# A change to a kernel

A Trainium2 kernel in raw Bass. Each change is traced through the code before it is run; then its result is given, and at the end why.

## The inputs

From the reference program:

~~~python
D_MODEL = 1024
BATCH = 1
SEQ = 256
DEPTH = 2
CHUNK = 64
N_MIXERS = 2
LRU_WIDTH = D_MODEL
LRU_BLOCKS = 8
LRU_BLOCK = LRU_WIDTH // LRU_BLOCKS
CONV_WIDTH = 4
LRU_C = 8.0
FOX_HEADS = 16
FOX_HEAD_DIM = D_MODEL // FOX_HEADS
Q_BLOCK = 2 * CHUNK
D_FF = 7 * D_MODEL // 2
N_EXPERTS = 8
TOP_K = 2
RMS_EPS = 1e-6
N_LRU = (DEPTH + 1) // 2
N_FOX = DEPTH // 2
N_DENSE = (DEPTH + 1) // 2
N_MOE = DEPTH // 2
kernel_name = "hybrid_rglru_fox_moe_trunk"
_drawn_inputs = setup_inputs
def setup_inputs(seed: int = 0) -> dict:
    key = jax.random.key(seed)
    ks = jax.random.split(key, 24)
    f32 = jnp.float32
    nrm = lambda k, shape, s: jax.random.normal(k, shape, f32) * s
    D = D_MODEL
    u = jax.random.uniform(ks[8], (N_LRU, LRU_WIDTH), f32, minval=0.9, maxval=0.999)
    a0 = u ** (1.0 / LRU_C)
    log_lambda = jnp.log(a0) - jnp.log1p(-a0)
    return {
        "x": nrm(ks[0], (BATCH, SEQ, D), 1.0),
        "norm_mix": 1.0 + nrm(ks[1], (DEPTH, D), 0.01),
        "norm_ffn": 1.0 + nrm(ks[2], (DEPTH, D), 0.01),
        "lru_w_in": nrm(ks[3], (N_LRU, D, 2 * LRU_WIDTH), D ** -0.5),
        "lru_conv_w": nrm(ks[4], (N_LRU, CONV_WIDTH, LRU_WIDTH), CONV_WIDTH ** -0.5),
        "lru_conv_b": nrm(ks[5], (N_LRU, LRU_WIDTH), 0.01),
        "lru_w_a": nrm(ks[6], (N_LRU, LRU_BLOCKS, LRU_BLOCK, LRU_BLOCK), LRU_BLOCK ** -0.5),
        "lru_b_a": nrm(ks[7], (N_LRU, LRU_WIDTH), 0.01),
        "lru_w_x": nrm(ks[9], (N_LRU, LRU_BLOCKS, LRU_BLOCK, LRU_BLOCK), LRU_BLOCK ** -0.5),
        "lru_b_x": nrm(ks[10], (N_LRU, LRU_WIDTH), 0.01),
        "lru_log_lambda": log_lambda,
        "lru_w_out": nrm(ks[11], (N_LRU, LRU_WIDTH, D), LRU_WIDTH ** -0.5),
        "fox_w_in": nrm(ks[12], (N_FOX, D, 4 * D + FOX_HEADS), D ** -0.5),
        "fox_b_f": jax.random.uniform(ks[13], (N_FOX, FOX_HEADS), f32, minval=1.0, maxval=6.0),
        "fox_q_gain": 1.0 + nrm(ks[14], (N_FOX, FOX_HEAD_DIM), 0.01),
        "fox_k_gain": 1.0 + nrm(ks[15], (N_FOX, FOX_HEAD_DIM), 0.01),
        "fox_w_out": nrm(ks[16], (N_FOX, D, D), D ** -0.5),
        "ffn_w_gate": nrm(ks[17], (N_DENSE, D, D_FF), D ** -0.5),
        "ffn_w_up": nrm(ks[18], (N_DENSE, D, D_FF), D ** -0.5),
        "ffn_w_down": nrm(ks[19], (N_DENSE, D_FF, D), D_FF ** -0.5),
        "moe_router": nrm(ks[20], (N_MOE, D, N_EXPERTS), D ** -0.5),
        "moe_w_gate": nrm(ks[21], (N_MOE, N_EXPERTS, D, D_FF), D ** -0.5),
        "moe_w_up": nrm(ks[22], (N_MOE, N_EXPERTS, D, D_FF), D ** -0.5),
        "moe_w_down": nrm(ks[23], (N_MOE, N_EXPERTS, D_FF, D), D_FF ** -0.5),
    }
def setup_inputs(seed=0):
    import zlib
    import numpy as np
    out = dict(_drawn_inputs(seed))
    spreads = {}
    factors = {'lru_b_a': 8.0, 'lru_b_x': 4.031, 'fox_q_gain': 4.012, 'fox_k_gain': 4.042}
    for name, (base, spread) in spreads.items():
        noise = np.random.default_rng([zlib.crc32(name.encode()), seed]).standard_normal(out[name].shape)
        drawn = base * np.exp(spread * noise) if base else spread * noise
        out[name] = __import__('jax').numpy.asarray(drawn.astype(out[name].dtype))
    for name, factor in factors.items():
        out[name] = (out[name] * factor).astype(out[name].dtype)
    return out
~~~

## The kernel

This version passes the check below. Parts that the changes do not touch are left out, as marked.

~~~python
from contextlib import ExitStack
import concourse.bass as bass
from concourse import mybir
P = 128
D = 1024
KT = D // P
T = 256
TT = T // P
F = 3584
CW = 512
UK = 4
FC = F // CW
H = 16
HD = D // H
E = 8
# ... lines 16 to 23 left out
FFN_UNITS = FC * 6
# ... lines 25 to 29 left out
PAIR_UNITS = 2 * FFN_UNITS
# ... lines 31 to 39 left out
AX_X = mybir.AxisListType.X
def base(c):
    return 0 if c == 0 else 4 + 6 * (c - 1)
def down(c):
    return base(c + 1) + 4 if c < FC - 1 else FFN_UNITS - 2
# ... lines 45 to 62 stand in the diff
        steps = range(PAIR_U[p])
        stage("G", p, steps)
        if p:
            stage("D", p - 1, range(0, 2))
# ... lines 67 to 73 stand in the diff
HEAVY = [i for i, unit in enumerate(TABLE) if unit[0] == 0]
def at(count, per, i):
    return count if i is None else i * per + count
# ... lines 77 to 82 left out
class Group:
    def __init__(self, i, ahead=0):
        self.i, self.ahead, self.m0 = i, ahead, N_MOE + ahead * PAIR_UNITS
    def units(self, n):
        return at(self.m0 + n, PAIR_UNITS, self.i)
    def nth(self, n, per=1):
        return at(per * self.ahead + n, per, self.i)
    def twice(self, n):
        return at(2 * self.ahead + n, 2, self.i)
    def col(self, later=0):
        return at(2 * (self.ahead + later), 2, self.i)
    def unit(self, kind, job, p, n):
        return PLACE[kind, job, p, n % PAIR_U[p]]
    def landed(self, i):
        per = PER_SLOT[slot(i)]
        return at(16 * (LANDED[i] + self.ahead * per), 16 * per, self.i)
    def split(self, n):
# ... lines 100 to 106 stand in the diff
NC = 2 * E
def hybrid_trunk(nc, x, norm_mix, norm_ffn, lru_w_in, lru_conv_w, lru_conv_b, lru_w_a, lru_b_a, lru_w_x, lru_b_x,
                 lru_log_lambda, lru_w_out, fox_w_in, fox_b_f, fox_q_gain, fox_k_gain, fox_w_out, ffn_w_gate,
                 ffn_w_up, ffn_w_down, moe_router, moe_w_gate, moe_w_up, moe_w_down, out):
    with ExitStack() as ctx:
        def sem(name):
            return ctx.enter_context(nc.semaphore(name))
        def sb(name, shape, dt=F32, where=None):
            return (where or ctx).enter_context(nc.sbuf_tensor(name, shape, dt))
        ps = ctx.enter_context(nc.psum_tensor("ps", [P, 8, CW], F32))
# ... lines 117 to 122 left out
        whi = sb("whi", [P, HR, UK * CW], F32R)
        X = sb("X", [P, TT, D])
        with ExitStack() as r3:
# ... lines 126 to 131 stand in the diff
        junk = rows3[:, TT * D:]
        hT_hi = sb("hT_hi", [P, KT, T], F32R)
        hT_lo = sb("hT_lo", [P, KT, T], F32R)
        ident = sb("ident", [P, P])
        ident_r = sb("ident_r", [P, P], F32R)
        upper = sb("upper", [P, P])
        ones = sb("ones", [P, P])
        mask = sb("mask", [P, T])
        mask_r = sb("mask_r", [P, T], F32R)
# ... lines 141 to 149 left out
        rstd = sb("rstd", [P, 8])
        mhalf = sb("mhalf", [P, H])
        PAR_CONVW, PAR_CONVB, PAR_BA, PAR_BX, PAR_LAM, PAR_MIX, PAR_FFN = 0, 32, 40, 48, 56, 64, 80
        GAIN = [PAR_MIX, PAR_FFN, PAR_MIX + KT, PAR_FFN + KT]
# ... lines 154 to 165 left out
        ids = sb("ids", [P, NC + 1], I32)
# ... lines 167 to 183 left out
        with ExitStack() as a3:
# ... lines 185 to 187 left out
            kT = sb("kT", [P, KT, T], where=a3)
            sg = [sb(s, [P, TT, CW], where=a3) for s in ("sg_a", "sg_b")]
# ... lines 190 to 197 stand in the diff
            sb("aT_home", [P, 4 * D], where=a4)
            hn_hi = sb("hn_hi", [P, TT, D], F32R, where=a4)
            hn_lo = sb("hn_lo", [P, TT, D], F32R, where=a4)
            with ExitStack() as g4:
                gb = sb("gb", [P, D], where=g4)
            gt = sb("gt", [P, 2 * CW], where=a4)
            gl = sb("gl", [P, CW], where=a4)
            S = sb("S", [P, TT, 2 * P], F32R, where=a4)
            ST = sb("ST", [P, 2, T], F32R, where=a4)
            tk = sb("tk", [P, 12, TT, E], where=a4)
# ... lines 208 to 211 left out
            vals = sb("vals", [P, 6, E], where=a4)
# ... lines 213 to 215 left out
            cols = sb("cols", [P, 2 * TT, 2], where=a4)
            weight = sb("weight", [P, 2], where=a4)
# ... lines 218 to 220 left out
        xg_hi, xg_lo = (h[:, 0:D].rearrange("p (k s) -> p k s", s=P) for h in (hTf_hi, hTf_lo))
        y_hi = (hTf_hi[:, D:2 * D], yl_hi[:])
        y_lo = (hTf_lo[:, D:2 * D], yl_lo[:])
# ... lines 224 to 234 left out
        lo_done = sem("lo_done")
        used = sem("used")
        x_in, par_in, wax_in, small_in, gb_in = (sem(s) for s in ("x_in", "par_in", "wax_in", "small_in", "gb_in"))
        consts, pow_done, gx_done = sem("consts"), sem("pow_done"), sem("gx_done")
        par_T, xn_T, gate_r, gate_i, f_mm, f_cum, f_T, qk_T, scored, probs_T, pv_done, o_T, routed, slotted = (
# ... lines 240 to 244 left out
        f_silu, f_ahi, squared, f_exp, fT_hi_done, qk_done, v_done, g_sig, exped, pT_done, o_hi, w_exp, hn_hi_done = (
            sem(s) for s in ("f_silu", "f_ahi", "squared", "f_exp", "fT_hi_done", "qk_done", "v_done", "g_sig",
                             "exped", "pT_done", "o_hi", "w_exp", "hn_hi_done"))
        chain, par_done, ms_done, xn_done, h_lo, conv_done, lam_neg, lam_done, small_lo, m2_done, z_done, z_lo = (
            sem(s) for s in ("chain", "par_done", "ms_done", "xn_done", "h_lo", "conv_done", "lam_neg", "lam_done",
                             "small_lo", "m2_done", "z_done", "z_lo"))
        x_done, f_act, f_alo, f_neg, f_log, f_negF, fT_lo_done, ssq_done, qn_done, nmax = (
            sem(s) for s in ("x_done", "f_act", "f_alo", "f_neg", "f_log", "f_negF", "fT_lo_done", "ssq_done",
                             "qn_done", "nmax"))
        o_done, o_lo, hn_done, hn_lo_done, picked, w_diff, listed, counted, edges, qkg_done, const_r = (
            sem(s) for s in ("o_done", "o_lo", "hn_done", "hn_lo_done", "picked", "w_diff", "listed", "counted",
                             "edges", "qkg_done", "const_r"))
        m_T, m_TS, m_gat = (sem(s) for s in ("m_T", "m_TS", "m_gat"))
        m_scat = [sem(f"m_scat{j}") for j in range(2)]
        m_yhi, m_silu, m_thi, m_ST, m_xh = (sem(s) for s in ("m_yhi", "m_silu", "m_thi", "m_ST", "m_xh"))
        m_ylo, m_acc, m_act, m_tlo, m_S, m_xl, m_col, m_fin = (
            sem(s) for s in ("m_ylo", "m_acc", "m_act", "m_tlo", "m_S", "m_xl", "m_col", "m_fin"))
# ... lines 262 to 268 stand in the diff
        def swiglu_units(gate, up, dn):
            def d(c):
# ... lines 271 to 302 left out
        def _(sp):
            for t in range(TT):
                sp.dma_start(X[:, t], x[0, t * P:(t + 1) * P, :]).then_inc(x_in, 16)
            for load in par_loads[4:]:
                sp.dma_start(*load).then_inc(par_in2, 16)
            for n, (w, rows, col) in enumerate(front_units()):
                if n == RR:
                    sp.wait_ge(used, 1)
                elif n > RR:
                    sp.wait_ge(lo_done, n - RR)
                sp.dma_start(raw[:, n % RR].rearrange("p (k n) -> p k n", k=UK), unit_of(w, rows, col)
                             ).then_inc(landed[n % RR], 16)
                if n == 4:
# ... lines 316 to 324 stand in the diff
                                                       "o (k p) n -> p (o k) n", p=P)
                    if group is OPENING and i == 0:
                        sp.wait_ge(lo_done, N_MOE - 1)
                        sp.wait_ge(used, N_MOE)
                    if group is not OPENING or last_in_slot(i) >= 0:
                        sp.wait_ge(used, group.units(last_in_slot(i) + 1))
                    sp.dma_start(ring[:, slot(i)].rearrange("p (k n) -> p k n", k=tiles), src
                                 ).then_inc(arrived[slot(i)], 16)
            sp.wait_ge(listed, 1)
            pair_loads(OPENING)
            pair_loads(SECOND)
            sp.wait_ge(counted, 1)
# ... lines 337 to 389 left out
        def _(act):
# ... lines 391 to 416 left out
            def transposed_hi(r, ks=range(KT)):
                for k in ks:
                    act.wait_ge(xn_T, 4 * r + k // 2 + 1)
                    nc.scalar.activation(hT_hi[:, k], ps[:, T_BANK0[r] + k // 2, (k % 2) * T:(k % 2 + 1) * T], ACT.Copy,
                                         scale=par[:, GAIN[r] + k:GAIN[r] + k + 1]).then_inc(h_hi, 1)
# ... lines 422 to 513 left out
            for cc in range(5):
# ... lines 515 to 528 left out
                if 1 <= cc <= 4:
# ... lines 530 to 533 left out
                    nc.scalar.activation(dst.rearrange("p c t -> p (c t)"),
                                         ps[:, 2 * q:2 * q + 2].rearrange("p b n -> p (b n)"), ACT.Copy,
                                         scale=qkg[:, q // 2:q // 2 + 1]).then_inc(qk_done, 1)
                if cc == 4:
                    for t in range(TT):
                        nc.scalar.activation(V[:, t, 0:CW], ps[:, bank + t], ACT.Copy,
                                             scale=rstd[:, 4 + t:5 + t]).then_inc(v_done, 1)
# ... lines 541 to 609 left out
            outputs_T_hi(2, 3)
            transposed_hi(3, LEFT)
# ... lines 612 to 631 stand in the diff
                nc.scalar.activation(y_hi[job], both(0) if job == 0 else ps[:, 2], ACT.Copy,
                                     scale=weight[:, job:job + 1]).then_inc(m_yhi, 1)
            def silu(group, p):
                act.wait_ge(used, group.units(group.unit("G", 0, p, -1) + 1))
                nc.scalar.activation(gt[:, 0:PAIR_W[p]], both(4, PAIR_W[p]), ACT.Silu).then_inc(m_silu, 1)
            def act_T_hi(group, p):
                bank = T_BANK[p > 0]
                act.wait_ge(m_T, group.nth(p + 1, PAIRS))
                nc.scalar.activation(aT_hi[:, p % 2].rearrange("p a s -> p (a s)")[:, 0:PAIR_W[p]],
                                     both(bank, PAIR_W[p]), ACT.Copy).then_inc(m_thi, 1)
            def light_silu(group, p):
                n = PAIR_W[p] // 2
                act.wait_ge(used, group.units(group.unit("G", 1, p, -1) + 1))
                nc.scalar.activation(gl[:, 0:n], ps[:, 6, 0:n], ACT.Silu).then_inc(l_silu, 1)
            def light_T_copy(group, p):
                act.wait_ge(l_T, group.nth(p + 1, PAIRS))
                nc.scalar.activation(light_T(p), light_T_bank(p), ACT.Copy).then_inc(l_copied, 1)
            def selection_T(group):
                act.wait_ge(m_TS, group.nth(1))
                if group is not OPENING:
                    act.wait_ge(m_scat[1], group.nth(0))
                nc.scalar.activation(ST[:].rearrange("p j t -> p (j t)"), ps[:, 0], ACT.Copy)
                nc.scalar.activation(weight[:], ps[:, 1, 0:6:3], ACT.Copy).then_inc(m_ST, 1)
            def gathered(group, following):
                gathered_hi(following)
                hi_to(PAIR_UNITS - 1, group)
                nxt[0] = 0
                hi_to(HEAVY[0], following)
                gathered_lo(following)
# ... lines 661 to 671 stand in the diff
                        act_T_hi(group, 0)
                        hi_to(unit("G", 0, 1, 0) + 3, group)
                        light_T_copy(group, 0)
                    hi_to(unit("G", 1, p, -1) + 3, group)
# ... lines 676 to 698 left out
            pair(OPENING, SECOND)
            pair(SECOND, Group(0, 2))
            act.wait_ge(counted, 1)
            loops = act.value_load(nblk_i[0:1, 0:1], min_val=LOOPS, max_val=LOOPS_MAX)
            with act.Fori(0, loops) as n:
# ... lines 704 to 714 stand in the diff
            def tokens_unit(m, b, src, k0, tiles, dst, first, last, steps=range(UK), between=None):
                pe.wait_ge(lo_done, at(m, FFN_UNITS, b))
                for k in steps:
                    for t in range(tiles):
                        hi, lo = src(k0 + k, t)
# ... lines 720 to 724 left out
                    if k == UK - 1:
                        ins.then_inc(used, 1)
# ... lines 727 to 736 left out
            def weights_unit(m, bank, half, columns=range(4)):
                pe.wait_ge(lo_done, m)
                for c in columns:
                    dst = ps[:, bank + c // 2, (c % 2) * T:(c % 2 + 1) * T]
                    for k in range(UK):
                        kk = half * UK + k
                        wh, wl = (w[:, m % n, k * CW + c * P:k * CW + (c + 1) * P] for w, n in ((whi, HR), (wlo, LR)))
                        mm(dst, wh, hT_hi[:, kk], start=half == 0 and k == 0 and c % 2 == 0, stop=False,
                           skip_group_check=True)
                        mm(dst, wh, hT_lo[:, kk], start=False, stop=False, skip_group_check=True)
                        ins = mm(dst, wl, hT_hi[:, kk], start=False, stop=half == 1 and k == UK - 1,
                                 skip_group_check=True)
# ... lines 749 to 929 left out
            def values(*rounds):
                for r in rounds:
# ... lines 932 to 934 left out
                    for a in range(4):
# ... lines 936 to 940 left out
                        ins = mm(dst, pT[:, r % 2, a], V[:, kt, vs], start=r % 3 == 0 and a == 0, stop=kt == qt,
                                 skip_group_check=True)
# ... lines 943 to 1027 left out
            def keep_busy(count):
                for n in range(count):
                    mm(ps[:, 4 + n % 2], ident_r[:], hT_hi[:, 0:2].rearrange("p k t -> p (k t)"), start=True,
                       stop=True)
            def router(ks):
                for k in ks:
                    pe.wait_ge(h_lo, 24 + k + 1)
                    for t in range(TT):
                        hi, lo = of_hT(k, t)
                        for n, a in enumerate((hi, lo)):
                            ins = mm(ps[:, 7, t * 2 * E:(t + 1) * 2 * E], a, rw2[:, k],
                                     start=t == 0 and k == 0 and n == 0, stop=k == KT - 1 and n == 1,
                                     skip_group_check=True)
# ... lines 1041 to 1045 left out
            stream_transposes(3, 1)
            keep_busy(3)
            router(RIGHT).then_inc(routed, 1)
# ... lines 1049 to 1079 stand in the diff
                for job in range(2):
                    for t in range(TT):
                        mm(ps[:, 0, job * T + t * P:job * T + (t + 1) * P], S[:, t, job * P:(job + 1) * P],
                           ident_r[:], start=job == 0 and t == 0, stop=True, skip_group_check=True)
# ... lines 1084 to 1090 left out
            def act_transposes(group, p):
                bank = T_BANK[p > 0]
                pe.wait_ge(m_act, group.nth(p + 1, PAIRS))
# ... lines 1094 to 1097 left out
            def light_transposes(group, p):
                pe.wait_ge(l_act, group.nth(p + 1, PAIRS))
                for a in range(PAIR_W[p] // P // 2):
                    ins = nc.tensor.transpose(ps[:, 3, a * P:(a + 1) * P], paired_rows(gl, a), ident[:])
# ... lines 1102 to 1119 stand in the diff
                pe.wait_ge(lo_done, group.split(HEAVY.index(i)))
                for k in range(tiles):
                    hi, lo = src(k)
                    for h in range(width // CW):
                        cols = slice(k * width + h * CW, k * width + (h + 1) * CW)
# ... lines 1125 to 1127 left out
                ins.then_inc(used, 1)
            def light_unit(group, i, src, bank, first, last):
                tiles, width = UK * CW // TABLE[i][4], TABLE[i][4]
                half = width // 2
                pe.wait_ge(arrived[slot(i)], group.landed(i))
                for k in range(tiles):
                    for g in range(2):
                        cols = slice(k * width + g * half, k * width + (g + 1) * half)
                        ins = mm(ps[g * HD:(g + 1) * HD, bank, 0:half], src(k), ring[:, slot(i), cols],
                                 start=first and k == 0, stop=last and k == tiles - 1, skip_group_check=True)
                ins.then_inc(used, 1)
# ... lines 1139 to 1146 left out
            def down_unit(group, job, p, n):
                i = group.unit("D", job, p, n)
                edge = (p == 0 and n == 0, p == PAIRS - 1 and n == PAIR_U[p] - 1)
                if job == 0:
                    heavy_unit(group, i, lambda k: (aT_hi[:, p % 2, 2 * n + k], aT_lo[:, p % 2, 2 * n + k]), 0, *edge)
                else:
                    light_unit(group, i, lambda k: aTl[:, p % 2, 2 * n + k], 2, *edge)
            def pair(group, following):
                pe.wait_ge(m_xh, group.nth(1))
                pe.wait_ge(m_xl, group.nth(1))
                pe.wait_ge(m_xs, group.nth(1))
                for p in range(PAIRS):
                    for job, n in turns(range(PAIR_U[p])):
                        if p and n == 0 and job == 1:
                            pe.wait_ge(l_silu, group.nth(p, PAIRS))
                        if p and n == 0 and job == 0:
                            pe.wait_ge(*((m_act, group.nth(1, PAIRS)) if p == 1 else (m_tlo, group.nth(p, PAIRS))))
                        if p == 1 and n == 0 and job == 0:
                            pe.wait_ge(m_ST, group.nth(1))
                            act_transposes(group, 0)
                        half_unit(group, "G", job, p, n)
                        if p == 1 and n == 0 and job == 0:
                            if group is not OPENING:
                                pe.wait_ge(m_acc, group.twice(2))
                            light_transposes(group, 0)
                    if p == 0:
                        if group is not OPENING:
                            pe.wait_ge(m_ylo, group.twice(0))
                            pe.wait_ge(m_ST, group.nth(0))
                            scatter(0)
                    else:
                        for job, n in turns(range(0, 2)):
                            if n == 0:
                                pe.wait_ge((m_tlo, l_copied)[job], group.nth(p, PAIRS))
                            down_unit(group, job, p - 1, n)
                    for job, n in turns(range(PAIR_U[p])):
                        if p and n == 0 and job == 1:
                            pe.wait_ge(l_act, group.nth(p, PAIRS))
                        if n == 0 and job == 0:
                            pe.wait_ge(m_silu, group.nth(p + 1, PAIRS))
                        half_unit(group, "U", job, p, n)
                        if p == 0 and n == 1 and job == 0:
                            pe.wait_ge(*((m_col, 1) if group is OPENING else (m_acc, group.twice(1))))
# ... lines 1190 to 1199 left out
                                act_transposes(group, p)
                pe.wait_ge(l_copied, group.nth(PAIRS, PAIRS))
# ... lines 1202 to 1222 stand in the diff
            loops = pe.value_load(nblk_i[0:1, 0:1], min_val=LOOPS, max_val=LOOPS_MAX)
            with pe.Fori(0, loops) as n:
                pair(Group(n, 2), Group(n, 3))
# ... lines 1226 to 1237 stand in the diff
            links = [0]
            def mark(ins):
# ... lines 1240 to 1243 left out
            def link(ins):
                mark(ins)
                settle()
            nxt = [1]
            def lo_to(n, group=None):
                if group is None:
                    while nxt[0] <= min(n, N_MOE - 1):
                        m = nxt[0]
                        dve.wait_ge(hi_done, m)
                        if m >= LR:
                            dve.wait_ge(used, m - LR + 1)
                        nc.vector.tensor_tensor(wlo[:, m % LR], raw[:, m % RR], whi[:, m % HR].bitcast(F32),
                                                ALU.subtract).then_inc(lo_done, 1)
                        nxt[0] += 1
                    return
                while nxt[0] < FFN_UNITS and HEAVY[nxt[0]] <= n:
                    q, i = nxt[0], HEAVY[nxt[0]]
                    dve.wait_ge(hi_done, group.split(q))
                    nc.vector.tensor_tensor(lows[:, slot(i)], ring[:, slot(i)],
                                            whi[:, 1 + q % SPLIT].bitcast(F32), ALU.subtract).then_inc(lo_done, 1)
                    nxt[0] += 1
# ... lines 1265 to 1326 left out
            for ch in range(2):
                lo_to(2 * ch + 3)
                cs = range(4 * ch, 4 * ch + 4)
                for w in range(CONV):
                    for c in cs:
                        src = xpad[:, c, w:w + T]
                        scale = par[:, PAR_CONVW + 8 * w + c:PAR_CONVW + 8 * w + c + 1]
# ... lines 1334 to 1502 left out
            def outputs_T_lo(*rounds):
                for r in rounds:
                    dve.wait_ge(o_hi, r + 1)
                    nc.vector.tensor_tensor(oT_lo[:, 2 * r:2 * r + 2].rearrange("p k t -> p (k t)"), ps[:, O_BANKS[r]],
                                            oT_hi[:, 2 * r:2 * r + 2].rearrange("p k t -> p (k t)").bitcast(F32),
                                            ALU.subtract).then_inc(o_lo, 1)
# ... lines 1509 to 1521 left out
            lo_to(N_FOXOUT)
            outputs_T_lo(0, 1)
            lo_to(N_FOXOUT + 1)
            outputs(2)
# ... lines 1526 to 1534 stand in the diff
            rank = tk[:, 1]
            for t in range(TT):
                ins = nc.vector.tensor_scalar(rank[:, t], iota[:, 0:E], -1.0, float(E + 1), ALU.mult, ALU.add)
            link(ins)
            link(nc.vector.tensor_tensor(order[:], iota[:, 0:E].unsqueeze(2).to_broadcast([P, E, E]),
# ... lines 1540 to 1558 left out
            link(nc.vector.tensor_reduce(tk[:, 2].rearrange("p t e -> p (t e)"),
                                         above.rearrange("p t e f -> p (t e) f"), AX_X, ALU.add))
            nc.vector.tensor_scalar(tk[:, 9], tk[:, 2], 1.5, None, ALU.is_lt).then_inc(picked, 1)
            nc.vector.tensor_scalar(tk[:, 3], tk[:, 2], 0.0, None, ALU.is_equal)
# ... lines 1563 to 1572 stand in the diff
                                             order[:].unsqueeze(1).to_broadcast([P, n, E, E]), ALU.mult))
                link(nc.vector.tensor_reduce(ranked[:, rows].rearrange("p v r -> p (v r)"),
                                             prod[:, rows].rearrange("p v r e -> p (v r) e"), AX_X, ALU.add))
            def in_pairs(a):
# ... lines 1577 to 1591 stand in the diff
            settle()
            link(nc.vector.tensor_tensor(order[:], srt[:, 1].unsqueeze(1).to_broadcast([P, E, E]),
# ... lines 1594 to 1616 stand in the diff
                link(nc.vector.reciprocal(tv[:, 5], tv[:, 4]))
                link(nc.vector.tensor_tensor(tv[:, 6], tv[:, 3], tv[:, 5], ALU.mult))
                nc.vector.tensor_tensor(tk[:, 7], tk[:, 3], bc(tv[:, 5]), ALU.mult)
                link(nc.vector.tensor_tensor(tk[:, 8], tk[:, 6], bc(tv[:, 6]), ALU.mult))
                link(nc.vector.tensor_tensor(vals[:, 2:4], tk[:, 7], tk[:, 8], ALU.add))
                by_rank(slice(2, 4))
                nc.vector.tensor_copy(cols[:, TT:2 * TT], ranked[:, 2:4, 0:E:BOTH]).then_inc(m_col, 1)
            def expert_lists():
                for v in range(4):
                    nc.vector.tensor_copy(in_pairs(tab[:, v, 0:E]), by_size(ranked[:, v]))
                for v in range(2, 4):
                    nc.vector.tensor_copy(in_pairs(tab[:, v, E:NC]), by_size(ranked[:, v])).then_inc(m_acc, 1)
                nc.vector.tensor_scalar(tab[:, 0:2, E:NC:2], ranked[:, 0:2, 0:BOTH], -float(P), None, ALU.add)
                nc.vector.tensor_scalar(tab[:, 0:2, E + 1:NC:2], ranked[:, 0:2, BOTH:E], -float(HD), None, ALU.add)
                nc.vector.tensor_copy(in_pairs(ids[:, E:NC]), by_size(ranked[:, 4]))
                nc.vector.tensor_scalar(srt[:, 0], vals[:, 5], float(P) + 0.5, None, ALU.is_gt)
                link(nc.vector.tensor_scalar(srt[:, 1], vals[:, 5], float(HD) + 0.5, None, ALU.is_gt))
                link(nc.vector.tensor_reduce(cnt, srt[:], AX_X, ALU.add))
                link(nc.vector.tensor_scalar(cnt[:, 1:2], cnt[:, 1:2], -float(BOTH), None, ALU.add))
                link(nc.vector.tensor_tensor(cnt[:, 0:1], cnt[:, 0:1], cnt[:, 1:2], ALU.max))
                nc.vector.tensor_scalar(nblk_i[:], cnt[:, 0:1], float(LOOPS), None, ALU.add).then_inc(counted, 1)
# ... lines 1638 to 1648 left out
            def y_to_lo(job, count):
                dve.wait_ge(m_yhi, count)
                nc.vector.scalar_tensor_tensor(out=y_lo[job], in0=both(0) if job == 0 else ps[:, 2],
                                               scalar=weight[:, job:job + 1], in1=y_hi[job].bitcast(F32),
                                               op0=ALU.mult, op1=ALU.subtract).then_inc(m_ylo, 1)
            def accumulate(j, group):
                dve.wait_ge(m_scat[j], group.nth(0))
                xj = X[:, :, j * CW:(j + 1) * CW]
                nc.vector.tensor_tensor(xj, ps[:, 2 * j:2 * j + 2], xj, ALU.add).then_inc(m_acc, 1)
            def product(group, p):
                n, bank = PAIR_W[p], 4
                dve.wait_ge(used, group.units(group.unit("U", 0, p, -1) + 1))
                dve.wait_ge(m_silu, group.nth(p + 1, PAIRS))
                nc.vector.tensor_tensor(gt[:, 0:n], gt[:, 0:n], both(bank, n), ALU.mult).then_inc(m_act, 1)
            def act_T_lo(group, p):
                n, bank = PAIR_W[p], T_BANK[p > 0]
                dve.wait_ge(m_thi, group.nth(p + 1, PAIRS))
                nc.vector.tensor_tensor(aT_lo[:, p % 2].rearrange("p a s -> p (a s)")[:, 0:n], both(bank, n),
                                        aT_hi[:, p % 2].rearrange("p a s -> p (a s)")[:, 0:n].bitcast(F32),
                                        ALU.subtract).then_inc(m_tlo, 1)
            def light_product(group, p):
                n = PAIR_W[p] // 2
                dve.wait_ge(used, group.units(group.unit("U", 1, p, -1) + 1))
# ... lines 1672 to 1679 stand in the diff
                nxt[0] = 0
                lo_to(HEAVY[0], following)
                light_rows(following)
# ... lines 1683 to 1698 stand in the diff
                        if group is not OPENING:
                            dve.wait_ge(m_acc, group.twice(0))
                            accumulate(0, group)
                        if following is not None:
# ... lines 1703 to 1713 left out
                    else:
# ... lines 1715 to 1718 left out
                        lo_to(unit("D", 1, p - 1, 3) + 2, group)
                        act_T_lo(group, p)
                if following is None:
                    lo_to(PAIR_UNITS - 1, group)
# ... lines 1723 to 1728 stand in the diff
            pair(SECOND, Group(0, 2))
            dve.wait_ge(counted, 1)
            loops = dve.value_load(nblk_i[0:1, 0:1], min_val=LOOPS, max_val=LOOPS_MAX)
            with dve.Fori(0, loops) as n:
# ... lines 1733 to 1745 stand in the diff
                    xj = X[:, t, j * CW:(j + 1) * CW]
                    nc.vector.tensor_tensor(xj, ps[:, 4 + 2 * j + t], xj, ALU.add).then_inc(m_fin, 1)
# ... lines 1748 to 1768 left out
~~~

## The check

Each version is built for the chip and then run in the instruction-level simulator with its race detector on. The run must end, and the outputs must be finite and agree with the reference within bounds. A version can fail by a data race, a semaphore race, a deadlock, NaN or inf, wrong values, a read of memory that it has not written, or a refusal by the build. The simulator fills memory that was never written with NaN and refuses most reads of bytes that still belong to an earlier tile. The race detector takes semaphore waits and drains, with what follows from them, as order. Queue order serves between TensorE's matmuls and transposes, except in the row-tile case below; on another engine it does not order a compute instruction's write after an earlier compute instruction's read, whatever the distance. It also counts as data races, when nothing orders them, two engines on one PSUM bank and 32-partition quadrant, reads included; two matmuls from different row tiles of one tiling mode into one bank and quadrant; and two Pool instructions in which different Q7 cores both read or both write the same 16 partitions, the cores being counted from each operand's start partition. A wait on an engine's compute instruction covers its earlier compute instructions. Most reads of SBUF or PSUM bytes last written under another tensor's name are refused, padding included.

## Change 1, to the kernel above

~~~diff
--- before.py
+++ after.py
@@ -45,18 +45,18 @@
 PAIRS = 4
 PAIR_W = [2 * CW, 2 * CW, 2 * CW, CW]
 PAIR_U = [w // CW * 2 for w in PAIR_W]
-def turns(steps):
+def turns(steps, jobs=(1, 0)):
     for b in range(0, len(steps), RUN):
-        for job in (1, 0):
+        for job in jobs:
             for n in steps[b:b + RUN]:
                 yield job, n
 def pair_table():
     units, place = [], {}
-    def stage(kind, p, steps):
+    def stage(kind, p, steps, jobs=(1, 0)):
         width = D if kind == "D" else PAIR_W[p]
         tiles = UK * CW // width
         row, col = (p * 2 * UK, 0) if kind == "D" else (0, p * 2 * CW)
-        for job, n in turns(steps):
+        for job, n in turns(steps, jobs):
             place[kind, job, p, n] = len(units)
             units.append((job, "GUD".index(kind), row + n * tiles, col, width))
     for p in range(PAIRS):
@@ -67,7 +67,7 @@
         stage("U", p, steps)
         if p:
             stage("D", p - 1, range(2, PAIR_U[p - 1]))
-    stage("D", PAIRS - 1, range(PAIR_U[PAIRS - 1]))
+    stage("D", PAIRS - 1, range(PAIR_U[PAIRS - 1]), (0, 1))
     assert len(units) == PAIR_UNITS == len(place)
     return units, place
 TABLE, PLACE = pair_table()
@@ -100,7 +100,7 @@
         return at(N_MOE + self.ahead * FFN_UNITS + n, FFN_UNITS, self.i)
 def freed(q):
     return HEAVY[q - SPLIT] + 1 - (PAIR_UNITS if q < SPLIT else 0)
-LIGHT_DONE = PLACE["D", 1, PAIRS - 1, PAIR_U[PAIRS - 1] - 1] + 1
+HEAVY_DONE = PLACE["D", 0, PAIRS - 1, PAIR_U[PAIRS - 1] - 1] + 1
 OPENING, SECOND = Group(0), Group(0, 1)
 BOTH = E // 2
 LOOPS, LOOPS_MAX = BOTH - 3, E - 3
@@ -126,6 +126,7 @@
             rows3 = sb("rows3", [P, 3 * D], where=r3)
         with ExitStack() as l3:
             yl_hi, yl_lo = (sb(s, [P, CW], F32R, where=l3) for s in ("yl_hi", "yl_lo"))
+            sb("yl_gap", [P, D], where=l3)
             xl = sb("xl", [P, KT, HD], where=l3)
         sb("rows3_home", [P, 3 * D])
         xn = rows3[:, 0:TT * D].rearrange("p (t d) -> p t d", t=TT)
@@ -190,8 +191,6 @@
             V = sb("V", [P, TT, D], where=a3)
             pT = sb("pT", [P, 2, 4, P], where=a3)
         with ExitStack() as a4:
-            with ExitStack() as h4:
-                hn = sb("hn", [P, TT, D], where=h4)
             with ExitStack() as t4:
                 aT_hi = sb("aT_hi", [P, 2, 2 * UK, P], F32R, where=t4)
                 aT_lo = sb("aT_lo", [P, 2, 2 * UK, P], F32R, where=t4)
@@ -262,7 +261,6 @@
         m_xs, l_silu, l_act, l_T, l_copied = (sem(s) for s in ("m_xs", "l_silu", "l_act", "l_T", "l_copied"))
         arrived = [sem(f"arrived{i}") for i in range(RING)]
         out_done, sumsq_v, par_in2, ff_T = sem("out_done"), sem("sumsq_v"), sem("par_in2"), sem("ff_T")
-        left_done = sem("left_done")
         h_f_done, xn_act = sem("h_f_done"), sem("xn_act")
         def unit_of(w, rows, col):
             return w[rows * P:(rows + UK) * P, col * CW:(col + 1) * CW].rearrange("(k p) n -> p k n", p=P)
@@ -316,9 +314,11 @@
                     sp.dma_start(wax[:, 0], lru_w_a[0].rearrange("h i j -> i h j")).then_inc(wax_in, 16)
                     sp.dma_start(wax[:, 1], lru_w_x[0].rearrange("h i j -> i h j")).then_inc(wax_in, 16)
             def pair_loads(group):
-                experts = tuple(sp.value_load(ids[0:1, bass.ds(group.col() + job, 1)], min_val=0, max_val=E - 1)
-                                for job in range(2))
+                experts = [None, None]
                 for i, (job, matrix, row, col, width) in enumerate(TABLE):
+                    if experts[job] is None:
+                        experts[job] = sp.value_load(ids[0:1, bass.ds(group.col() + job, 1)], min_val=0,
+                                                     max_val=E - 1)
                     tiles = UK * CW // width
                     src = expert_w[matrix][bass.ds(experts[job], 1), row * P:(row + tiles) * P, col:col + width
                                            ].rearrange("o (p k) n -> p (o k) n" if width == D and matrix == 2 else
@@ -612,20 +612,22 @@
             stream_squares(3, 0)
             transposed_hi(3, RIGHT)
             stream_squares(3, 1)
+            act.wait_ge(pow_done, 12)
+            act.wait_ge(hn_done, 2)
             for t in range(TT):
-                act.wait_ge(hn_done, t + 1)
-                nc.scalar.activation(hn_hi[:, t], hn[:, t], ACT.Copy).then_inc(hn_hi_done, 1)
+                nc.scalar.activation(hn_hi[:, t], xn[:, t], ACT.Copy, scale=rstd[:, 6 + t:7 + t]
+                                     ).then_inc(hn_hi_done, 1)
             def both(bank, n=2 * CW):
                 return ps[:, bank:bank + 2].rearrange("p b n -> p (b n)")[:, 0:n]
-            def pair_view():
-                return ps[:, 4:8].rearrange("p b n -> p (b n)").rearrange("p (k c) -> p k c", c=2 * P)
+            def pair_view(bank=4):
+                return ps[:, bank:bank + 4].rearrange("p b n -> p (b n)").rearrange("p (k c) -> p k c", c=2 * P)
             def gathered_hi(group):
                 act.wait_ge(m_gat, group.nth(1, 2))
                 nc.scalar.activation(xg_hi[:], pair_view()[:, :, 0:P], ACT.Copy)
                 nc.scalar.activation(xl[:], pair_view()[:, :, P:P + HD], ACT.Copy).then_inc(m_xh, 1)
             def gathered_lo(group):
                 act.wait_ge(m_gat, group.nth(2, 2))
-                nc.scalar.activation(xg_lo[:], pair_view()[:, :, 0:P], ACT.Copy).then_inc(m_xl, 1)
+                nc.scalar.activation(xg_lo[:], pair_view(0 if group is OPENING else 4)[:, :, 0:P], ACT.Copy).then_inc(m_xl, 1)
             def y_to_hi(job, done, weighed):
                 act.wait_ge(used, done)
                 act.wait_ge(m_ST, weighed)
@@ -661,11 +663,12 @@
             def pair(group, following):
                 unit = group.unit
                 nxt[0] = 1
+                if group is not OPENING:
+                    y_to_hi(0, group.units(HEAVY_DONE - PAIR_UNITS), group.nth(0))
                 hi_to(4, group)
                 if group is not OPENING:
-                    y_to_hi(1, group.units(LIGHT_DONE - PAIR_UNITS), group.nth(0))
+                    y_to_hi(1, group.units(0), group.nth(0))
                     hi_to(5, group)
-                    y_to_hi(0, group.units(0), group.nth(0))
                 for p in range(PAIRS):
                     if p == 1:
                         hi_to(unit("G", 0, 1, 0) + 2, group)
@@ -704,11 +707,8 @@
                 pair(Group(n, 2), Group(n, 3))
             last = Group(loops, 2)
             pair(last, None)
-            y_to_hi(1, last.units(LIGHT_DONE), last.nth(1))
-            for h in range(2):
-                act.wait_ge(*((left_done, 1), (used, last.units(PAIR_UNITS)))[h])
-                nc.scalar.activation(y_hi[0][:, h * CW:(h + 1) * CW], ps[:, h], ACT.Copy, scale=weight[:, 0:1]
-                                     ).then_inc(m_yhi, 1)
+            y_to_hi(0, last.units(HEAVY_DONE), last.nth(1))
+            y_to_hi(1, last.units(PAIR_UNITS), last.nth(1))
         @block.tensor
         def _(pe):
             mm = nc.tensor.matmul
@@ -1049,31 +1049,33 @@
             keep_busy(8)
             pe.wait_ge(picked, 1)
             sel = tk[:, 9]
-            mm(ps[:, 7, 32:32 + E], upper[:], sel[:, 0], start=True, stop=True, skip_group_check=True)
-            mm(ps[:, 7, 40:40 + E], ones[:], sel[:, 0], start=False, stop=False, skip_group_check=True)
-            mm(ps[:, 7, 40:40 + E], upper[:], sel[:, 1], start=False, stop=True, skip_group_check=True)
-            mm(ps[:, 7, 64:64 + E], ones[:], sel[:, 0], start=False, stop=False, skip_group_check=True)
+            mm(ps[:, 7, 64:64 + E], ones[:], sel[:, 0], start=True, stop=False, skip_group_check=True)
             mm(ps[:, 7, 64:64 + E], ones[:], sel[:, 1], start=False, stop=True,
                skip_group_check=True).then_inc(slotted, 1)
-            keep_busy(21)
+            mm(ps[:, 6, 32:32 + E], upper[:], sel[:, 0], start=True, stop=True, skip_group_check=True)
+            mm(ps[:, 6, 40:40 + E], ones[:], sel[:, 0], start=False, stop=False, skip_group_check=True)
+            mm(ps[:, 6, 40:40 + E], upper[:], sel[:, 1], start=False, stop=True,
+               skip_group_check=True).then_inc(slotted, 1)
+            keep_busy(10)
             def gather(group, part):
                 pe.wait_ge(m_S, group.nth(1))
                 h = (hn_hi, hn_lo)[part]
+                bank = 0 if group is OPENING and part else 4
                 for k in range(KT):
                     for t in range(TT):
-                        ins = mm(ps[:, 4 + k // 2, k % 2 * T:(k % 2 + 1) * T], h[:, t, k * P:(k + 1) * P], S[:, t],
+                        ins = mm(ps[:, bank + k // 2, k % 2 * T:(k % 2 + 1) * T], h[:, t, k * P:(k + 1) * P], S[:, t],
                                  start=k % 2 == 0 and t == 0, stop=t == 1, skip_group_check=True)
                 ins.then_inc(m_gat, 1)
             def scatter_one(bank, job, j, t):
                 rows = slice(j * HD, (j + 1) * HD) if job else slice(0, P)
                 cols = slice(0, CW) if job else slice(j * CW, (j + 1) * CW)
                 for q, y in enumerate((y_hi[job], y_lo[job])):
-                    ins = mm(ps[:, bank], ST[rows, job, t * P:(t + 1) * P], y[rows, cols], start=job == 1 and q == 0,
-                             stop=job == 0 and q == 1)
+                    ins = mm(ps[:, bank], ST[rows, job, t * P:(t + 1) * P], y[rows, cols], start=job == 0 and q == 0,
+                             stop=job == 1 and q == 1)
                 return ins
             def scatter(j):
                 for t in range(TT):
-                    for job in (1, 0):
+                    for job in range(2):
                         ins = scatter_one(2 * j + t, job, j, t)
                 ins.then_inc(m_scat[j], 1)
             def selection_transposes(group):
@@ -1102,18 +1104,6 @@
                 ins.then_inc(l_T, 1)
             def heavy_halves(i):
                 return whi[:, 1 + HEAVY.index(i) % SPLIT], lows[:, slot(i)]
-            def last_unit(group, p, n):
-                i = group.unit("D", 0, p, n)
-                w_hi, w_lo = heavy_halves(i)
-                pe.wait_ge(lo_done, group.split(HEAVY.index(i)))
-                for h in range(2):
-                    for k in range(UK // 2):
-                        hi, lo = aT_hi[:, p % 2, 2 * n + k], aT_lo[:, p % 2, 2 * n + k]
-                        cols = slice(k * D + h * CW, k * D + (h + 1) * CW)
-                        mm(ps[:, h], hi, w_hi[:, cols], start=False, stop=False)
-                        mm(ps[:, h], hi, w_lo[:, cols], start=False, stop=False)
-                        ins = mm(ps[:, h], lo, w_hi[:, cols], start=False, stop=k == UK // 2 - 1)
-                    ins.then_inc((left_done, used)[h], 1)
             def heavy_unit(group, i, src, bank, first, last):
                 tiles, width = UK * CW // TABLE[i][4], TABLE[i][4]
                 w_hi, w_lo = heavy_halves(i)
@@ -1202,21 +1192,18 @@
                 pe.wait_ge(m_tlo, group.nth(PAIRS, PAIRS))
                 if following is not None:
                     gather(following, 0)
-                for job, n in turns(range(2)):
-                    if job == 0 and n == 1 and following is None:
-                        last_unit(group, PAIRS - 1, 1)
-                    else:
-                        down_unit(group, job, PAIRS - 1, n)
+                for job, n in turns(range(2), (0, 1)):
+                    down_unit(group, job, PAIRS - 1, n)
                     if following is not None and job == 0 and n == 0:
                         pe.wait_ge(m_xh, following.nth(1))
                         gather(following, 1)
             pe.wait_ge(hn_hi_done, 2)
             gather(OPENING, 0)
             pe.wait_ge(hn_lo_done, 2)
+            gather(OPENING, 1)
             pe.wait_ge(m_xh, 1)
-            gather(OPENING, 1)
-            for n in range(12):
-                mm(ps[:, n % 2, 0:T], ident_r[:], mask_r[:], start=True, stop=True)
+            for n in range(6):
+                mm(ps[:, 4 + n % 2, 0:T], ident_r[:], mask_r[:], start=True, stop=True)
             pair(OPENING, SECOND)
             pair(SECOND, Group(0, 2))
             pe.wait_ge(counted, 1)
@@ -1226,12 +1213,12 @@
             last = Group(loops, 2)
             pair(last, None)
             pe.wait_ge(m_ST, last.nth(1))
-            for job in (1, 0):
+            for job in range(2):
+                pe.wait_ge(m_ylo, last.twice(1 + job))
                 for j in range(2):
-                    pe.wait_ge(m_ylo, last.twice(2 + j if job == 0 else 1))
                     for t in range(TT):
                         ins = scatter_one(4 + 2 * j + t, job, j, t)
-                        if job == 0:
+                        if job == 1:
                             ins.then_inc(m_scat[j], 1)
         @block.vector
         def _(dve):
@@ -1526,9 +1513,17 @@
             outputs(3)
             lo_to(N_FOXOUT + 3)
             outputs_T_lo(2, 3)
+            def gained(j):
+                cols = slice(j * CW, (j + 1) * CW)
+                if j == 0:
+                    dve.wait_ge(gb_in, 16)
+                dve.wait_ge(x_done, 5 + j)
+                nc.vector.tensor_tensor(xn[:, :, cols], X[:, :, cols], gb[:, cols].unsqueeze(1).to_broadcast([P, TT, CW]),
+                                        ALU.mult).then_inc(hn_done, 1)
             for j in range(2):
                 dve.wait_ge(used, N_FOXOUT + j + 3)
                 add_to_x(X_BANKS[j], j)
+                gained(j)
                 if j == 0:
                     transposed_lo(3, LEFT)
                     stream_mean_squares(3, 0)
@@ -1563,10 +1558,6 @@
             nc.vector.tensor_scalar(tk[:, 6], tk[:, 2], 1.0, None, ALU.is_equal)
             nc.vector.tensor_scalar(vals[:, 4], iota[:, 0:E], -1.0, None, ALU.add)
             dve.wait_ge(pow_done, 12)
-            dve.wait_ge(gb_in, 16)
-            def normed_rows(t):
-                nc.vector.scalar_tensor_tensor(out=hn[:, t], in0=X[:, t], scalar=rstd[:, 6 + t:7 + t], in1=gb[:],
-                                               op0=ALU.mult, op1=ALU.mult).then_inc(hn_done, 1)
             def by_rank(rows):
                 n = rows.stop - rows.start
                 link(nc.vector.tensor_tensor(prod[:, rows], vals[:, rows].unsqueeze(2).to_broadcast([P, n, E, E]),
@@ -1577,15 +1568,12 @@
                 return a.rearrange("p (n j) -> p j n", j=2)
             def by_size(a):
                 return a.rearrange("p (j n) -> p j n", j=2)
-            normed_rows(0)
             dve.wait_ge(slotted, 1)
             counts = ps[:, 7, 64:64 + E]
             link(nc.vector.scalar_tensor_tensor(out=srt[:, 0], in0=counts, scalar=float(E), in1=rank[:, 0],
                                                 op0=ALU.mult, op1=ALU.add))
             mark(nc.vector.tensor_tensor(order[:], srt[:, 0].unsqueeze(1).to_broadcast([P, E, E]),
                                          srt[:, 0].unsqueeze(2).to_broadcast([P, E, E]), ALU.is_ge))
-            nc.vector.tensor_tensor(vals[:, 0:2], ps[:, 7, 32:48].rearrange("p (t e) -> p t e", e=E), tk[:, 9],
-                                    ALU.mult)
             settle()
             mark(nc.vector.tensor_reduce(srt[:, 1], order[:], AX_X, ALU.add))
             nc.vector.tensor_copy(vals[:, 5], counts)
@@ -1594,23 +1582,26 @@
                                          iota[:, 0:E].unsqueeze(2).to_broadcast([P, E, E]), ALU.is_equal))
             by_rank(slice(4, 5))
             nc.vector.tensor_copy(in_pairs(ids[:, 0:E]), by_size(ranked[:, 4])).then_inc(listed, 1)
-            normed_rows(1)
+            dve.wait_ge(slotted, 2)
+            link(nc.vector.tensor_tensor(vals[:, 0:2], ps[:, 6, 32:48].rearrange("p (t e) -> p t e", e=E), tk[:, 9],
+                                         ALU.mult))
             by_rank(slice(0, 2))
             for job in range(2):
                 for t in range(TT):
                     ins = nc.vector.tensor_scalar(S[:, t, job * P:(job + 1) * P], (iota, iota2)[job][:],
                                                   ranked[:, t, job * BOTH:job * BOTH + 1], None, ALU.is_equal)
             ins.then_inc(m_S, 1)
+            for t in range(TT):
+                dve.wait_ge(hn_hi_done, t + 1)
+                nc.vector.scalar_tensor_tensor(out=hn_lo[:, t], in0=xn[:, t], scalar=rstd[:, 6 + t:7 + t],
+                                               in1=hn_hi[:, t].bitcast(F32), op0=ALU.mult, op1=ALU.subtract
+                                               ).then_inc(hn_lo_done, 1)
             link(nc.vector.scalar_tensor_tensor(out=tk[:, 4], in0=tk[:, 3], scalar=-BIG, in1=logits, op0=ALU.mult,
                                                 op1=ALU.add))
             nc.vector.tensor_reduce(tv[:, 0], logits, AX_X, ALU.max)
             link(nc.vector.tensor_reduce(tv[:, 1], tk[:, 4], AX_X, ALU.max))
             link(nc.vector.tensor_tensor(tv[:, 2], tv[:, 1], tv[:, 0], ALU.subtract))
             nc.vector.tensor_tensor(tv[:, 2], tv[:, 2], rstd[:, 6:8], ALU.mult).then_inc(w_diff, 1)
-            for t in range(TT):
-                dve.wait_ge(hn_hi_done, t + 1)
-                nc.vector.tensor_tensor(hn_lo[:, t], hn[:, t], hn_hi[:, t].bitcast(F32), ALU.subtract
-                                        ).then_inc(hn_lo_done, 1)
             def expert_weights():
                 dve.wait_ge(w_exp, 1)
                 link(nc.vector.tensor_scalar(tv[:, 4], tv[:, 3], 1.0, None, ALU.add))
@@ -1672,8 +1663,10 @@
                 dve.wait_ge(l_silu, group.nth(p + 1, PAIRS))
                 nc.vector.tensor_tensor(gl[:, 0:n], gl[:, 0:n], ps[:, 7, 0:n], ALU.mult).then_inc(l_act, 1)
             def light_rows(group):
-                dve.wait_ge(m_xl, group.nth(1))
-                nc.vector.tensor_tensor(xl[:], ps[:, 4:8].rearrange("p b n -> p (b n)").rearrange(
+                bank = 0 if group is OPENING else 4
+                dve.wait_ge(m_xh, group.nth(1))
+                dve.wait_ge(m_gat, group.nth(2, 2))
+                nc.vector.tensor_tensor(xl[:], ps[:, bank:bank + 4].rearrange("p b n -> p (b n)").rearrange(
                     "p (k c) -> p k c", c=2 * P)[:, :, P:P + HD], xl[:], ALU.add).then_inc(m_xs, 1)
             def finished(group, following):
                 lo_to(PAIR_UNITS - 1, group)
@@ -1683,16 +1676,11 @@
             def pair(group, following):
                 unit = group.unit
                 nxt[0] = 1
-                if group is OPENING:
-                    lo_to(2, group)
-                    expert_weights()
                 lo_to(4, group)
-                if group is OPENING:
-                    expert_lists()
-                else:
-                    y_to_lo(1, group.twice(-1))
+                if group is not OPENING:
+                    y_to_lo(0, group.twice(-1))
                     lo_to(5, group)
-                    y_to_lo(0, group.twice(0))
+                    y_to_lo(1, group.twice(0))
                 for p in range(PAIRS):
                     if p == 0:
                         lo_to(unit("G", 0, 0, -1) + 2, group)
@@ -1723,6 +1711,8 @@
                 else:
                     finished(group, following)
             light_rows(OPENING)
+            expert_weights()
+            expert_lists()
             nxt[0] = 0
             lo_to(HEAVY[0], OPENING)
             pair(OPENING, SECOND)
@@ -1733,13 +1723,8 @@
                 pair(Group(n, 2), Group(n, 3))
             last = Group(loops, 2)
             pair(last, None)
-            y_to_lo(1, last.twice(1))
-            for h in range(2):
-                half = slice(h * CW, (h + 1) * CW)
-                dve.wait_ge(m_yhi, last.twice(2 + h))
-                nc.vector.scalar_tensor_tensor(out=y_lo[0][:, half], in0=ps[:, h], scalar=weight[:, 0:1],
-                                               in1=y_hi[0][:, half].bitcast(F32), op0=ALU.mult, op1=ALU.subtract
-                                               ).then_inc(m_ylo, 1)
+            for job in range(2):
+                y_to_lo(job, last.twice(1 + job))
             for j in range(2):
                 for t in range(TT):
                     dve.wait_ge(m_scat[j], last.nth(1 + t))
~~~

### Trace

1. The hunks, in order.
- `turns` and `stage` take `jobs`. The last D stage runs (0, 1). `HEAVY_DONE` replaces `LIGHT_DONE`.
- `yl_gap` [P, D] is added in `l3` before `xl`. `hn` and `left_done` are removed.
- SP: each expert id is loaded at its first use.
- ACT: `hn_hi` comes from `xn` scaled by `rstd`, after `pow_done` 12 and `hn_done` 2. `gathered_lo(OPENING)` reads banks 0-3. `y_to_hi` runs job 0, then job 1.
- PE: counts stay in bank 7, slots go to bank 6, `slotted` is incremented twice. `gather(OPENING, 1)` writes banks 0-3. The scatter starts with job 0. `last_unit` is removed. The warm-up matmuls move to banks 4/5 after `m_xh` 1.
- DVE: `gained(j)` writes `xn`. The slot read waits for `slotted` 2. `hn_lo` comes from `xn`. `light_rows` waits for `m_xh` and `m_gat` instead of `m_xl`. `expert_weights` and `expert_lists` move ahead of the pairs. `y_to_lo` runs job 0, then job 1.

2. Layout. `rows3` is 3·D floats: `xn` is 0..2047 and `junk` is 2048..3071. `l3` aliases it: `yl_hi` 0..511, `yl_lo` 512..1023. `xl` (8·64 = 512 floats) used to sit at 1024..1535. With `yl_gap` it sits at 2048..2559, over `junk` and clear of `xn`. The total is 2560 ≤ 3072, so nothing grows. `gathered_hi` writes `xl` while DVE may still read `xn` for `hn_lo`, and the gap keeps these apart. `yl_hi` is first written in `pair(SECOND)`, which follows `used` counts that follow `hn_lo_done` 2 on PE. Removing `hn` removes only an alias of `aT_hi` and `aT_lo`.

3. `gained(j)`. `dve.wait_ge(x_done, 5 + j)` orders the read of `X` after the add. The body of `add_to_x` and the earlier users of `xn` are left out. ACT reads `xn` after `hn_done` 2. DVE reads it after `hn_hi_done`, which implies that wait. The `rstd[:, 6:8]` read is covered by `pow_done` 12 on both engines. An SBUF source with a pointer scale is legal for ACT.

4. Slot matmuls. Bank 7, columns 64..71: `start=True`, then one accumulate, then `slotted` 1. Bank 6: `start=True` on columns 32..39 clears the bits of the bank. Columns 40..47 therefore overwrite first and accumulate second, then `slotted` 2. DVE reads bank 7 after 1 while PE writes bank 6, a different bank. DVE reads bank 6 after 2. `keep_busy` uses banks 4/5. `gather(OPENING, 0)` writes banks 4-7 after `m_S` 1, which DVE raises after its reads of banks 6 and 7, so that wait closes it.

5. Opening gathers. `gather(OPENING, 0)` writes banks 4-7 and makes `m_gat` 1. `gather(OPENING, 1)` writes banks 0-3 and makes `m_gat` 2. The removed `m_xh` wait before it is unneeded because the banks differ. The warm-up matmuls on banks 4/5 follow `pe.wait_ge(m_xh, 1)`, so ACT's reads of banks 4-7 are complete.

6. Readers of the second gather. Could ACT and DVE meet on one bank?
- ACT `gathered_lo`: `act.wait_ge(m_gat, group.nth(2, 2))`, then it reads `pair_view(...)[:, :, 0:P]` and increments `m_xl`.
- DVE `light_rows`: `dve.wait_ge(m_xh, group.nth(1))`, `dve.wait_ge(m_gat, group.nth(2, 2))`, then it reads columns `P:P + HD` of the same view.
- For OPENING, `nth(2, 2)` = 2·0 + 2 = 2 and the bank is 0 on both sides. The view is k = 0..7 with 256 columns each, so bank b holds k = 2b and 2b+1. ACT reads columns 0..127 and 256..383 of each of banks 0-3. DVE reads columns 128..191 and 384..447 of the same banks. Both use all 128 partitions.
- The removed line `dve.wait_ge(m_xl, group.nth(1))` was the order between the two reads.

7. Does another wait restore that order? `m_xh` is raised by the second activation of `gathered_hi`. It covers that instruction and earlier ACT instructions, not `gathered_lo`, which comes after it. Before `light_rows(OPENING)`, DVE waits for `hn_hi_done`, `slotted` and `pow_done`. All of them precede the gathers. In the other direction, `gathered_lo` waits only on `m_gat`, never on `m_xs`. Both engines are released by the same increment of `m_gat` to 2. The ACT call site for OPENING is left out.

8. The fully printed case is SECOND. In `gathered`, ACT runs `gathered_hi(following)`, two `hi_to` calls and `gathered_lo(following)`, with `m_gat` at 2·1 + 2 = 4 and banks 4-7. In `finished`, DVE runs `lo_to(PAIR_UNITS - 1, group)`, `lo_to(HEAVY[0], following)` and `light_rows(following)`. The `lo_to` waits are on `hi_done`, raised by the `hi_to` calls that stand before `gathered_lo`. So `gathered_lo` is not covered, and both engines read banks 4-7 after `m_gat` 4 with nothing between them. The same holds in every loop trip and for `last`. The check counts two engines on one bank and quadrant as a race, reads included. The Trainium skill, "PSUM — Partial Sum Buffer", states that a ScalarE read against a VectorE read collides even on disjoint columns. This is a data race.

9. The reordered last D stage. `gather(following, 1)` still follows job 0, n 0 and `m_xh`. ACT reads banks 0-1 after `used` reaches `HEAVY_DONE`, while the light units write only bank 2. Job 1 waits for `group.units(0)`, the end of the pair. On DVE, `twice(-1)` for SECOND is 1 and `twice(0)` is 2, matching the new order of `m_yhi`. `scatter(0)` waits for `m_ylo` at `twice(0)`, which covers both jobs.

10. Final scatter. `m_ylo` stands at `last.twice(0)` before the end, and jobs 0 and 1 make it `twice(1)` and `twice(2)`, as PE waits. `start` is on job 0, q 0, which is now the first matmul of each bank. Job 1 uses 64-row operands after full-row ones. For one bank, j is fixed, so only one such row tile writes it.

11. The moved `expert_weights` waits for `w_exp` 1, whose ACT producer is left out. If it lay inside ACT's opening pair after a `hi_to` that needs DVE, a hang would be possible, but this would come after `light_rows(OPENING)`. The lazy `value_load` reads the same `ids` columns after `listed`.

12. Weighing. The fault of steps 6 to 8 comes from a removed wait. No semaphore orders the two reads on any schedule, and it arises at the opening gather or at latest for SECOND. The possible hang of step 11 depends on unseen lines and would come later than the opening read. The forecast is a data race on PSUM between `gathered_lo` on ACT and `light_rows` on DVE.

Verdict before the run: it fails with a data race (chance of passing: 4 in 100).

### Result

The version failed with a data race.

~~~text
PsumBankConflict: PSUM bank conflict (core 0): DVE READ(ps) and the earlier Activation READ(ps) both use PSUM bank 0, partitions 0-31, and nothing orders them: the earlier instruction is Activation instruction #265 and engine DVE is only synchronized with Activation instructions through #264.
Prior Instruction I-2799 : ACT Activation wait:S[m_gat]>=2 out=[dt.float32r@hT_lo_set:[[2048, 128], [1, 1024]]] in=[dt.float32@ps_set:[[4096, 128], [256, 8], [1, 128]], 0, 1, 0] func=ActivationFunctionType.Copy  update:S[m_xl]++1
Current Instruction I-11044 : DVE TensorTensor wait:S[m_gat]>=2 out=[dt.float32@xl_set:[[512, 128], [1, 512]]] in=[dt.float32@ps_set+128:[[4096, 128], [256, 8], [1, 64]], dt.float32@xl_set:[[512, 128], [1, 512]]] op=AluOpType.add  update:S[m_xs]++1
~~~

## Trying a fix

Steps 6 to 8 found this fault. DVE I-11044 is `light_rows(OPENING)`, and I-2799, Activation #265, is `gathered_lo(OPENING)`. Both are released by `m_gat` 2 and read bank 0, while DVE is covered only through #264. The removed `m_xl` wait must return, which mends SECOND and later groups too.

~~~diff
--- before.py
+++ after.py
@@ -1665,6 +1665,5 @@
             def light_rows(group):
                 bank = 0 if group is OPENING else 4
-                dve.wait_ge(m_xh, group.nth(1))
-                dve.wait_ge(m_gat, group.nth(2, 2))
+                dve.wait_ge(m_xl, group.nth(1))
                 nc.vector.tensor_tensor(xl[:], ps[:, bank:bank + 4].rearrange("p b n -> p (b n)").rearrange(
                     "p (k c) -> p k c", c=2 * P)[:, :, P:P + HD], xl[:], ALU.add).then_inc(m_xs, 1)
~~~

`m_xl` is raised by `gathered_lo`, so it covers that read, the earlier write of `xl` and, through its own wait, the gather. No cycle appears: `gathered_lo` does not wait for `m_xs`, and `lo_to(HEAVY[0], following)` still precedes `light_rows`. The opening banks, the swapped job order and the new layout count out. What remains is the unseen producer of `w_exp` and other left-out lines that the early stop may have hidden. Chance of passing: 84 in 100.

The patched version passed the check.

The run confirms that the order on `m_xl` removes the conflict and that no later fault stops the check; the patched version was not run on a chip. The patch cures the fault, giving up the add's freedom from `gathered_lo`. "must return" is too strong: for OPENING, `gathered_lo` could instead wait for `m_xs`, since `light_rows` needs `m_xh` and `m_gat`. SECOND and later groups were not tested alone.

## Why change 1 failed

The rule that decides the case is the check's own: two engines on one PSUM bank and 32-partition quadrant need an order, reads included. Before the change, the `m_xl` wait in `light_rows` supplied it for every group.

A chip would be harmed where the reads overlap: the skill page that step 8 names reports a collision error and mostly wrong read data for such a pair.

The trace in hindsight. The forecast was right. Steps 6 and 7 decided it: the removed `m_xl` wait, the shared `m_gat` 2, and `m_xh` not covering `gathered_lo`. Step 8 calls SECOND "the fully printed case", which is false: the body of `hi_to` and the lines of ACT's `pair` in which `gathered` would be called are left out. On recount one more detail is false: step 2 calls `hn` an alias of `aT_hi` and `aT_lo`, but `hn` (2·1024 = 2048 floats) and `aT_hi` (2·8·128 = 2048 floats) both come first in `a4`, so of these two `hn` lay over `aT_hi` alone. The forecast did not rest on either.

The message settles what step 7 left open: the race is at OPENING, bank 0. Step 8's race for later groups was not reached; the patched version orders those reads with the same `m_xl` wait. Step 11's possible hang rested on the left-out `w_exp` producer; the patched version keeps that move and ends. Step 2 assumed allocation offsets, and step 3 rested on the left-out `add_to_x`; the patched version keeps both changes and passes.

To carry over. When a wait on another engine's read is replaced by a wait on the producing matmul, check whether ScalarE and VectorE then read the same PSUM bank and quadrant with no order between them. Disjoint columns do not separate them.
